# A change to a kernel

A Trainium2 kernel in raw Bass. Each change is traced through the code before it is run; then its result is given, and at the end why.

## The inputs

From the reference program:

~~~python
D_MODEL = 1024
BATCH = 1
SEQ = 512
DEPTH = 1
DEC_BATCH = 8
DEC_SEQ = 4
PAST_LEN = 4096
PAGE_SIZE = 128
MLSTM_WIDTH = D_MODEL // 2
MLSTM_HEADS = 4
MLSTM_DK = MLSTM_WIDTH // MLSTM_HEADS
MLSTM_DV = MLSTM_WIDTH // MLSTM_HEADS
CONV_WIDTH = D_MODEL - MLSTM_WIDTH
CONV_KERNEL = 31
CONV_GROUPS = 8
MIX_WIDTH = MLSTM_WIDTH + CONV_WIDTH
CHUNK = 64
IN_COLS = 4 * MLSTM_WIDTH + 2 * MLSTM_HEADS + 2 * CONV_WIDTH
PEER_HEADS = 8
N_KEYS = 128
N_EXPERTS = N_KEYS * N_KEYS
PEER_TOPK = 16
PEER_KEY_DIM = 256
PEER_HALF = PEER_KEY_DIM // 2
PEER_BLOCK = 256
EPS = 1e-6
kernel_name = 'hymba_mlstm_conformer_peer_step'
_drawn_inputs = setup_inputs
def setup_inputs(seed: int = 0) -> dict:
    key = jax.random.key(seed)
    ks = jax.random.split(key, 24)
    f32 = jnp.float32
    nrm = lambda k, s: jax.random.normal(k, s, dtype=f32)
    x_prompt = nrm(ks[0], (BATCH, SEQ, D_MODEL))
    x_sample = nrm(ks[1], (DEC_BATCH, DEC_SEQ, D_MODEL))
    state_C = 0.1 * nrm(ks[2], (DEPTH, DEC_BATCH, MLSTM_HEADS, MLSTM_DK, MLSTM_DV))
    state_n = 0.5 * nrm(ks[3], (DEPTH, DEC_BATCH, MLSTM_HEADS, MLSTM_DK))
    state_m = nrm(ks[4], (DEPTH, DEC_BATCH, MLSTM_HEADS))
    state_conv = 0.5 * nrm(ks[5], (DEPTH, DEC_BATCH, CONV_KERNEL - 1, CONV_WIDTH))
    norm_mix = 1.0 + 0.02 * nrm(ks[6], (DEPTH, D_MODEL))
    w_in = nrm(ks[7], (DEPTH, D_MODEL, IN_COLS)) * D_MODEL ** -0.5
    b_i = 0.1 * nrm(ks[8], (DEPTH, MLSTM_HEADS))
    b_f = 3.0 + 0.5 * nrm(ks[9], (DEPTH, MLSTM_HEADS))
    b_gates = jnp.concatenate([b_i, b_f], axis=-1)
    w_dw = nrm(ks[10], (DEPTH, CONV_KERNEL, CONV_WIDTH)) * CONV_KERNEL ** -0.5
    b_dw = 0.02 * nrm(ks[11], (DEPTH, CONV_WIDTH))
    gn_gain = 1.0 + 0.02 * nrm(ks[12], (DEPTH, CONV_WIDTH))
    gn_bias = 0.02 * nrm(ks[13], (DEPTH, CONV_WIDTH))
    w_out = nrm(ks[14], (DEPTH, MIX_WIDTH, D_MODEL)) * MIX_WIDTH ** -0.5
    norm_ffn = 1.0 + 0.02 * nrm(ks[15], (DEPTH, D_MODEL))
    w_query = nrm(ks[16], (DEPTH, D_MODEL, PEER_HEADS * PEER_KEY_DIM)) * D_MODEL ** -0.5
    keys1 = nrm(ks[17], (DEPTH, PEER_HEADS, N_KEYS, PEER_HALF)) * PEER_HALF ** -0.5
    keys2 = nrm(ks[18], (DEPTH, PEER_HEADS, N_KEYS, PEER_HALF)) * PEER_HALF ** -0.5
    u_experts = nrm(ks[19], (DEPTH, N_EXPERTS, D_MODEL)) * D_MODEL ** -0.5
    v_experts = 0.1 * nrm(ks[20], (DEPTH, N_EXPERTS, D_MODEL))
    norm_final = 1.0 + 0.02 * nrm(ks[21], (D_MODEL,))
    return {'x_prompt': x_prompt, 'x_sample': x_sample,
            'state_C': state_C, 'state_n': state_n, 'state_m': state_m, 'state_conv': state_conv,
            'norm_mix': norm_mix, 'w_in': w_in, 'b_gates': b_gates, 'w_dw': w_dw, 'b_dw': b_dw,
            'gn_gain': gn_gain, 'gn_bias': gn_bias, 'w_out': w_out, 'norm_ffn': norm_ffn,
            'w_query': w_query, 'keys1': keys1, 'keys2': keys2, 'u_experts': u_experts,
            'v_experts': v_experts, 'norm_final': norm_final}
def setup_inputs(seed=0):
    import zlib
    import numpy as np
    out = dict(_drawn_inputs(seed))
    spreads = {}
    factors = {'b_dw': 3.539, 'gn_gain': 5.921, 'gn_bias': 7.27, 'norm_ffn': 8.0, 'norm_final': 2.741}
    for name, (base, spread) in spreads.items():
        noise = np.random.default_rng([zlib.crc32(name.encode()), seed]).standard_normal(out[name].shape)
        drawn = base * np.exp(spread * noise) if base else spread * noise
        out[name] = __import__('jax').numpy.asarray(drawn.astype(out[name].dtype))
    for name, factor in factors.items():
        out[name] = (out[name] * factor).astype(out[name].dtype)
    return out
~~~

## The kernel

This version passes the check below. Parts that the changes do not touch are left out, as marked.

~~~python
import concourse.bass as bass
from concourse import mybir
from contextlib import ExitStack
D = 1024
KC = D // 128
SEQ, NB, NT = 512, 8, 4
NS = NB * NT
H = 4
CC = 4
TAPS = 31
HIST = TAPS - 1
QC = 16
PH = 8
TOPK = 16
PICKS = PH * TOPK
EPS = 1e-6
NEG = -1e30
LOW = -3e38
PAIRS = [(0, 1, 16, 0), (1, 1, 8, 16), (2, 1, 5, 24), (3, 1, 4, 29), (4, 1, 3, 33), (5, 3, 2, 36), (8, 8, 1, 42)]
CAND = 50
HITS = 8
TILES = [(NS, 0, 0), (128, NS, 0), (128, 0, 1), (128, 128, 1), (128, 256, 1)]
GROUPS = [(0, 1), (2, 3, 4)]
WIDTH = [NS + 128, 384]
GMAX = 384
XN_SLOT = [0, 1, 2, 3, 0]
N_IN, N_OUT = 24, 8
N_W = N_IN + N_OUT + QC
W_SLOTS = 4
KINDS_IN = [("g", c) if h == 0 else ("a", c) for c in range(CC) for h in range(2)] + \
           [(kind, c) for kind in "kqvo" for c in range(H)]
PAUSE = 18
U_SLOTS, V_SLOTS = 8, 4
N_PICK = [PICKS * NS // 128] + [PICKS] * 4
FIRST_PICK = [sum(N_PICK[:t]) for t in range(5)]
BLOCK = 8
LEAD = 4
def pp_jobs():
    jobs = []
    for g, tiles in enumerate(GROUPS):
        jobs += [("xT", t, half) for t in tiles for half in range(2)]
        jobs += [("gate_i", g), ("gate_f", g)]
        jobs += [("in", g, i) for i in range(N_IN)]
        jobs += [("mean", g, c) for c in range(CC)] + [("var", g, c) for c in range(CC)]
        for t in tiles:
            jobs += [("kTr", t), ("hT", t)]
        jobs += [("out", g, j) for j in range(N_OUT)]
        jobs += [("x2T", t, half) for t in tiles for half in range(2)]
        for c in range(QC):
            jobs += [("query", g, c), ("score", g, c)]
    return {name: n for n, name in enumerate(jobs)}
class Steps:
    def __init__(self, engine, sem):
        self.engine, self.sem, self.n = engine, sem, 0
    def __call__(self, ins):
        self.n += 1
        ins.then_inc(self.sem, 1)
    def done(self, but=0):
        if self.n - but > 0:
            self.engine.wait_ge(self.sem, self.n - but)
def build(nc, a, o):
    f32, u32 = mybir.dt.float32, mybir.dt.uint32
    ALU, ACT, AX = mybir.AluOpType, mybir.ActivationFunctionType, mybir.AxisListType
    ds = bass.ds
    J = pp_jobs()
    with ExitStack() as ctx:
        def sb(name, shape, dt=f32):
            return ctx.enter_context(nc.sbuf_tensor(name, shape, dt))
        def sem(name):
            return ctx.enter_context(nc.semaphore(name))
        def view(region_, at, **dims):
            n = 1
            for d in dims.values():
                n *= d
            flat = region_[:, at:at + n]
            if len(dims) == 1:
                return flat
            names = " ".join(dims)
            return flat.rearrange(f"p ({names}) -> p {names}", **dims)
        W = sb("w_ring", [128, W_SLOTS, KC, 128])
        x = sb("x_res", [128, 5, D])
        xn = sb("x_normed", [128, 4, D])
# ... lines 83 to 94 left out
        qry = mixT[:, 0:2, :]
        u_ring = sb("u_ring", [128, U_SLOTS * D])
        v_ring = sb("v_ring", [128, V_SLOTS * D])
        U = [u_ring[:, s * D:(s + 1) * D] for s in range(U_SLOTS)]
        V = [v_ring[:, s * D:(s + 1) * D] for s in range(V_SLOTS)]
# ... lines 100 to 102 left out
        BT = view(v_ring, 3136, h=H, n=NS)
# ... lines 104 to 110 left out
        kw = view(scratch, 1024, h=H, e=128)
        kwS = sigo[0:NS, 2, :, :]
        R = view(scratch, 1536, k=7, n=128)[0:4]
        lf = scratch[0:4, 1536:1536 + GMAX]
        topv = view(scratch, 0, c=QC, k=TOPK)
        topi = view(scratch, 256, c=QC, k=TOPK)
        topf = view(scratch, 512, c=QC, k=TOPK)
        cand = view(scratch, 768, h=PH, c=CAND)
        ceid = view(scratch, 1168, h=PH, c=CAND)
        best = view(scratch, 1568, h=PH, k=TOPK)
        pos = view(scratch, 1696, h=PH, k=TOPK)
        posf = view(scratch, 1824, h=PH, k=TOPK)
        hit = view(scratch, 1952, k=HITS, c=CAND)
        eid = scratch[:, 2352:2480]
        idx = sb("expert_idx", [128, 3, PICKS], u32)
        sub = sb("score_minus_max", [128, 2, PICKS])
        dots = sb("dots", [128, 2, PICKS])
        z = sb("z", [128, 2, PICKS])
        u_idx = sb("u_idx_now", [128, 2, BLOCK], u32)
        v_idx = sb("v_idx_now", [128, 2, BLOCK], u32)
        diag = sb("diag", [128, V_SLOTS, 128])
        ident = sb("ident", [128, 128])
        fold = sb("fold", [128, NS])
        halves = sb("halves", [128, 128])
        negP = sb("neg_prompt", [128, 128])
        negS = sb("neg_sample", [NS, NS])
        sel = sb("sel", [4, H, 128])
        bmask = sb("batch_mask", [NS, NB])
        ones = sb("ones", [128, 1])
        iota_i = sb("iota_i", [128, CAND], mybir.dt.int32)
        iota = sb("iota", [128, CAND])
        zero = sb("zero", [4, 1])
        keepS = sb("keep_sample", [4, NS])
        dropS = sb("drop_sample", [4, NS])
        eps = sb("eps", [128, 1])
        gmix = sb("gain_mix", [128, KC])
        wg = sb("w_gates", [128, KC, 2 * H])
        bi = sb("b_i", [4, 1])
        bf = sb("b_f", [4, 1])
# ... lines 150 to 163 left out
        den = sb("den", [128, H])
        ss = sb("sum_squares", [128, 3, 5])
        rstd = sb("rstd", [128, 3, 5])
        zsum = sb("z_sum", [128, PH])
        credit = sb("credit", [128, 2])
        pp = [ctx.enter_context(nc.psum_tensor(f"pp{i}", [128, 512], f32)) for i in range(2)]
        pa = [ctx.enter_context(nc.psum_tensor(f"pa{i}", [128, 512], f32)) for i in range(4)]
        yps = ctx.enter_context(nc.psum_tensor("y", [128, D], f32))
# ... lines 172 to 174 left out
        DEC, DA, DB, DN = 16, 48, 52, 84
        ld_x = [sem(f"ld_x{t}") for t in range(5)]
        ld_small, ld_keys, ld_state, ld_gains = sem("ld_small"), sem("ld_keys"), sem("ld_state"), sem("ld_gains")
        w_land = [sem(f"w_land{s}") for s in range(W_SLOTS)]
        consts = sem("consts")
        pp_full, pp_free = sem("pp_full"), [sem(f"pp_free{i}") for i in range(2)]
        sumsq1, rstd1, xs_ready = sem("sumsq1"), sem("rstd1"), sem("xs_ready")
        neg_f, log_f = sem("neg_f"), sem("log_f")
        u_ready, centred, squared, normed = sem("u_ready"), sem("centred"), sem("squared"), sem("normed")
        mix_c, conv_done, hist_ready = sem("mix_c"), sem("conv_done"), sem("hist_ready")
        rows_set, rows_exp = sem("rows_set"), sem("rows_exp")
        att_in, att_e, att_w, att_p = sem("att_in"), sem("att_e"), sem("att_w"), sem("att_p")
        att_b, att_a, att_c, att_done = sem("att_b"), sem("att_a"), sem("att_c"), sem("att_done")
        bt_copied, bt_back, vm_ready, cs_new, cs_added = (
            sem("bt_copied"), sem("bt_back"), sem("vm_ready"), sem("cs_new"), sem("cs_added"))
        hs_ready, den_read = sem("hs_ready"), sem("den_read")
        sumsq2, xn_ready = sem("sumsq2"), sem("xn_ready")
        spread_x = sem("spread_x")
        scores_read, picked = sem("scores_read"), sem("picked")
        u_land = [sem(f"u_land{s}") for s in range(U_SLOTS)]
        v_land = [sem(f"v_land{s}") for s in range(V_SLOTS)]
        u_free, v_done, diag_ready = sem("u_free"), sem("v_done"), sem("diag_ready")
        staged = sem("staged")
        z_act, z_ready = sem("z_act"), sem("z_ready")
        sumsq3, y_ready = sem("sumsq3"), sem("y_ready")
        out_s, out_p, out_y = sem("out_s"), sem("out_p"), sem("out_y")
        s_act, s_dve, s_pool = sem("s_act"), sem("s_dve"), sem("s_pool")
        N_CONST = 21
        def filled(eng, job):
            eng.wait_ge(pp_full, J[job] + 1)
        def evacuated(eng, job):
            eng.wait_ge(pp_free[J[job] % 2], J[job] // 2 + 1)
        def bank(job):
            return pp[J[job] % 2]
        def free(job):
            return pp_free[J[job] % 2]
        def weight_job(n):
            g, i = divmod(n, N_W)
            if i < N_IN:
                return "in", g, i
            return ("out", g, i - N_IN) if i < N_IN + N_OUT else ("query", g, i - N_IN - N_OUT)
        block = ctx.enter_context(nc.Block())
        @block.sync
        def _(sp):
            def load_x(t):
                rows = TILES[t][0]
                src = a["x_sample"] if t == 0 else a["x_prompt"][(t - 1) * 128:t * 128, :]
                sp.dma_start(x[0:rows, t, :], src).then_inc(ld_x[t], 16)
            def load_w(n):
                if n >= W_SLOTS:
                    sp.wait_ge(pp_full, J[weight_job(n - W_SLOTS)] + 1)
                sp.dma_start(W[:, n % W_SLOTS, :, :], a["w_all"][n % N_W]).then_inc(w_land[n % W_SLOTS], 16)
            load_x(0)
            load_x(1)
            sp.dma_start(gmix[:, :], a["gain_mix"]).then_inc(ld_small, 16)
            sp.dma_start(wg[:, :, :], a["w_gates"]).then_inc(ld_small, 16)
            sp.dma_start(bi[:, :], a["b_gates"][0:H, :]).then_inc(ld_small, 16)
            sp.dma_start(bf[:, :], a["b_gates"][H:2 * H, :]).then_inc(ld_small, 16)
            for n in range(W_SLOTS):
                load_w(n)
            for dst, name in ((wdw[:, :, :], "w_dw"), (bdw[:, :], "b_dw"), (gng[:, :], "gn_gain"),
                              (gnb[:, :], "gn_bias"), (m0[:, :], "state_m"), (nsm[:, :, :], "state_n"),
                              (us[:, :, :, 0:HIST], "conv_hist")):
                sp.dma_start(dst, a[name]).then_inc(ld_small, 16)
            for t in (2, 3, 4):
                load_x(t)
            sp.dma_start(Cs, a["state_C"]).then_inc(ld_state, 16)
            sp.dma_start(keys[:, :, :], a["keys_T"]).then_inc(ld_keys, 16)
            sp.dma_start(gain[:, :], a["norm_ffn"].broadcast_to([128, D])).then_inc(ld_gains, 16)
            for n in range(W_SLOTS, N_W):
                load_w(n)
            sp.wait_ge(u_ready, 2)
            sp.dma_start(o["conv_s"], us[:, :, :, NT:NT + HIST]).then_inc(out_s, 16)
            sp.wait_ge(cs_added, H)
            sp.dma_start(o["C_s"], Cs).then_inc(out_s, 16)
            sp.dma_start(o["n_s"], nsm[:, :, :]).then_inc(out_s, 16)
            sp.dma_start(o["m_s"], m0[:, :]).then_inc(out_s, 16)
            sp.wait_ge(xn_ready, 1)
            for s in range(1, 4):
                sp.dma_start(xn[NS * s:NS * (s + 1), 0, :], xn[0:NS, 0, :]).then_inc(spread_x, 16)
            for n in range(N_W, 2 * N_W - QC + W_SLOTS):
                load_w(n)
            sp.wait_ge(u_ready, 4)
            sp.dma_start(o["conv_p"], up[:, :, GMAX:GMAX + HIST]).then_inc(out_p, 16)
            sp.wait_ge(att_done, 5)
            sp.dma_start(o["C_p"], Cp[:, :, :]).then_inc(out_p, 16)
            sp.dma_start(o["n_p"], npr[:, :]).then_inc(out_p, 16)
            sp.dma_start(o["m_p"], mprev[:, :]).then_inc(out_p, 16)
            sp.wait_ge(xn_ready, 5)
            sp.dma_start(gain[:, :], a["norm_final"].broadcast_to([128, D])).then_inc(ld_gains, 16)
            for n in range(2 * N_W - QC + W_SLOTS, 2 * N_W):
                load_w(n)
            for t in range(5):
                sp.wait_ge(y_ready, t + 1)
                dst = o["y_s"] if t == 0 else o["y_p"][(t - 1) * 128:t * 128, :]
                sp.dma_start(dst, x[0:TILES[t][0], t, :]).then_inc(out_y, 16)
            sp.wait_ge(out_y, 16 * 5)
            sp.wait_ge(out_s, 16 * 4)
            sp.wait_ge(out_p, 16 * 4)
        @block.gpsimd
        def _(pool):
# ... lines 276 to 282 left out
            def const(ins):
                n_const[0] += 1
                ins.then_inc(consts, 1)
# ... lines 286 to 327 left out
            rings = {"u": (a["u_experts"], u_idx, U, U_SLOTS, u_land, u_free),
                     "v": (a["v_experts"], v_idx, V, V_SLOTS, v_land, v_done)}
            def gathers(*streams):
                n = len(streams)
                base = turns[0]
                blocks = streams[0][3] - streams[0][2]
                with pool.Fori(0, blocks // 2) as i:
                    for h in range(2):
                        for kind, t, lo, _ in streams:
                            src = idx[:, t % 3, :]
                            pool.tensor_copy(rings[kind][1][:, h, :],
                                             src[:, ds(i * 2 * BLOCK + (lo + h) * BLOCK, BLOCK)]).then_inc(staged, 1)
                        pool.wait_ge(staged, i * 2 * n + (base + (h + 1) * n))
                        for r in range(BLOCK):
                            for kind, t, lo, _ in streams:
                                table, now, ring, slots, land, freed = rings[kind]
                                s = r % slots
                                pool.wait_ge(freed, i * 2 * BLOCK + ((lo + h) * BLOCK + r + FIRST_PICK[t] + 1))
                                pool.nop(nofuse=True)
                                pool.indirect_dma_start(
                                    out=ring[s], out_offset=None, in_=table,
                                    in_offset=bass.IndirectOffsetOnAxis(ap=now[:, h, r:r + 1], axis=0)
                                ).then_inc(land[s], 16)
                turns[0] += n * blocks
            pool.wait_ge(out_s, 16 * 4)
            pool.wait_ge(picked, 1)
            gathers(("u", 0, 0, 4))
            gathers(("v", 0, 0, 4))
            pool.wait_ge(picked, 2)
            gathers(("u", 1, 0, 16))
            gathers(("v", 1, 0, LEAD))
            pool.wait_ge(picked, 3)
            gathers(("u", 2, 0, 16 - LEAD), ("v", 1, LEAD, 16))
            gathers(("u", 2, 16 - LEAD, 16))
            for t in range(2, 4):
                pool.wait_ge(picked, t + 2)
                gathers(("u", t + 1, 0, 16), ("v", t, 0, 16))
            gathers(("v", 4, 0, 16))
        @block.tensor
        def _(pe):
            def job(name):
                n = J[name]
                if n >= 2:
                    pe.wait_ge(pp_free[n % 2], n // 2)
                return pp[n % 2]
            def transposes(name, src, rows, cols_of, count):
                p = job(name)
                for i in range(count):
                    ins = pe.transpose(p[:, i * 128:i * 128 + rows], cols_of(src, i), ident[0:rows, 0:rows])
                ins.then_inc(pp_full, 1)
            def weights(n):
                pe.wait_ge(w_land[n % W_SLOTS], 16 * (n // W_SLOTS + 1))
                return W[:, n % W_SLOTS, :, :]
            def project(name, g, n, actT, rows_out):
                w = weights(n)
                p = job(name)
                if rows_out:
                    parts = [(i, TILES[t][0], TILES[t][1]) for i, t in enumerate(GROUPS[g])]
                else:
                    parts = [(0, 128, 0)]
                for i, rows, col in parts:
                    for k in range(KC):
                        if rows_out:
# ... lines 391 to 415 left out
            def project_inputs(g, chunks):
                for i in chunks:
                    project(("in", g, i), g, g * N_W + i, xnT, KINDS_IN[i][0] in "ov")
            def conv_stats(g):
                n = WIDTH[g]
                pe.wait_ge(conv_done, g + 1)
                for c in range(CC):
                    p = job(("mean", g, c))
                    pe.matmul(p[:, 0:n], halves[:, :], cv[:, c, 0:n], start=True, stop=True).then_inc(pp_full, 1)
                for c in range(CC):
                    pe.wait_ge(squared, CC * g + c + 1)
                    p = job(("var", g, c))
                    pe.matmul(p[:, 0:n], halves[:, :], ct[:, c, 0:n], start=True, stop=True).then_inc(pp_full, 1)
            def attention(t):
                rows, col, g = TILES[t]
# ... lines 431 to 489 left out
            def outputs(g):
                pe.wait_ge(mix_c, CC * (g + 1))
                for t in GROUPS[g]:
                    evacuated(pe, ("hT", t))
                for j in range(N_OUT):
                    project(("out", g, j), g, g * N_W + N_IN + j, mixT, True)
            def sample_states(h):
                pe.wait_ge(vm_ready, h + 1)
                if h:
                    pe.wait_ge(cs_added, h)
                for half in range(2):
                    pe.matmul(yps[:, half * 512:(half + 1) * 512], kwS[:, h, :],
                              vm[h % 2][0:NS, 4 * half:4 * half + 4, :].rearrange("p b e -> p (b e)"),
                              start=True, stop=True)
                pe.matmul(pS[:, DN + h * NB:DN + (h + 1) * NB], kwS[:, h, :], bmask[:, :],
                          start=True, stop=True).then_inc(cs_new, 1)
            def queries(g):
                for t in GROUPS[g]:
                    rows = TILES[t][0]
                    pe.wait_ge(xn_ready, t + 1)
                    for half in range(2):
                        transposes(("x2T", t, half), xn, rows,
                                   lambda s, i, t=t, half=half, rows=rows:
                                   s[0:rows, XN_SLOT[t], (4 * half + i) * 128:(4 * half + i + 1) * 128], 4)
# ... lines 514 to 518 left out
                for c in range(QC):
                    project(("query", g, c), g, g * N_W + N_IN + N_OUT + c, xnT, False)
                    p = job(("score", g, c))
                    evacuated(pe, ("query", g, c))
                    for i, t in enumerate(GROUPS[g]):
                        rows, col, _ = TILES[t]
                        low = c // 4 * NS if t == 0 else 0
                        ins = pe.matmul(p[low:low + rows, i * 128:(i + 1) * 128], qry[:, c % 2, col:col + rows], keys[:, c, :],
                                        start=True, stop=True)
                    ins.then_inc(pp_full, 1)
                    if g == 0 and 2 <= c < 2 + 2 * H and c % 2 == 0:
                        sample_states(c // 2 - 1)
            def experts(t):
                rows, _, g = TILES[t]
                if t:
                    pe.wait_ge(y_ready, t)
                for half in range(2):
                    pe.matmul(yps[0:rows, half * 512:(half + 1) * 512], ident[0:rows, 0:rows],
                              x[0:rows, t, half * 512:(half + 1) * 512], start=True, stop=True, skip_group_check=True)
                first = FIRST_PICK[t]
                with pe.Fori(0, N_PICK[t] // BLOCK) as i:
                    for r in range(BLOCK):
                        s = r % V_SLOTS
                        pe.wait_ge(v_land[s], i * (16 * BLOCK // V_SLOTS) + 16 * (first // V_SLOTS + r // V_SLOTS + 1))
                        pe.wait_ge(diag_ready, i * BLOCK + (first + r + 1))
                        for half in range(2):
                            ins = pe.matmul(yps[0:rows, half * 512:(half + 1) * 512], diag[:, s, 0:rows],
                                            V[s][:, half * 512:(half + 1) * 512], start=False, stop=True,
                                            skip_group_check=True)
                        ins.then_inc(v_done, 1)
            pe.wait_ge(consts, N_CONST)
            inputs(0)
            project_inputs(0, range(PAUSE, N_IN))
            evacuated(pe, ("in", 0, N_IN - 1))
            evacuated(pe, ("in", 0, N_IN - 2))
            conv_stats(0)
            attention(0)
            attention(1)
            outputs(0)
            queries(0)
            inputs(1)
            experts(0)
            project_inputs(1, range(PAUSE, N_IN))
# ... lines 562 to 571 left out
        def _(act):
            step = Steps(act, s_act)
            A = act.activation
            def norm1(g):
                for t in GROUPS[g]:
                    rows = TILES[t][0]
                    act.wait_ge(ld_x[t], 16)
                    step.done()
                    step(A(xn[0:rows, XN_SLOT[t] if g == 0 else 2, :], x[0:rows, t, :], ACT.Square, accum_out=ss[0:rows, 0, t:t + 1]))
                step.done()
                lo, hi = GROUPS[g][0], GROUPS[g][-1] + 1
                A(ss[:, 0, lo:hi], ss[:, 0, lo:hi], ACT.Sqrt, bias=eps[:, :], scale=1.0 / D).then_inc(sumsq1, 1)
            def scale_x(g):
                act.wait_ge(rstd1, g + 1)
                for t in GROUPS[g]:
                    rows = TILES[t][0]
                    dst = x4n if t == 4 else xn[0:rows, XN_SLOT[t], :]
                    if t == 4:
                        act.wait_ge(vm_ready, H)
                    A(dst, x[0:rows, t, :], ACT.Copy, scale=rstd[0:rows, 0, t:t + 1]).then_inc(xs_ready, 1)
            def spread_T(name, t, half, gain):
                rows, col, _ = TILES[t]
                job = (name, t, half)
                filled(act, job)
                if gain:
                    for i in range(4):
                        k = 4 * half + i
                        ins = A(xnT[:, k, col:col + rows], bank(job)[:, i * 128:i * 128 + rows], ACT.Copy, scale=gmix[:, k:k + 1])
                else:
                    ins = A(xnT[:, 4 * half:4 * half + 4, col:col + rows],
                            bank(job)[:, :].rearrange("p (i n) -> p i n", i=4)[:, :, 0:rows], ACT.Copy)
                ins.then_inc(free(job), 1)
            def inputs(g):
# ... lines 605 to 611 left out
                for at, (kind, bias) in enumerate((("gate_i", bi), ("gate_f", bf))):
                    job = (kind, g)
                    filled(act, job)
                    A(rowsIF[:, at, 0:n], bank(job)[0:H, 0:n], ACT.Identity, bias=bias[:, :]).then_inc(free(job), 1)
                if g == 0:
                    log_rows(0)
# ... lines 618 to 620 left out
            def log_rows(g):
                n = WIDTH[g]
                act.wait_ge(neg_f, g + 1)
                step(A(lf[:, 0:n], lf[:, 0:n], ACT.Exp))
                step.done()
                A(lf[:, 0:n], lf[:, 0:n], ACT.Ln, bias=1.0).then_inc(log_f, 1)
# ... lines 627 to 654 left out
            def exp_rows(t):
                rows = TILES[t][0]
                nb = NB if t == 0 else 1
                act.wait_ge(rows_set, t + 1)
                step(A(R[:, 3:6, 0:rows], R[:, 3:6, 0:rows], ACT.Exp))
                A(decR[:, 0:nb], decR[:, 0:nb], ACT.Exp).then_inc(rows_exp, 1)
            def mixer(g):
                n = WIDTH[g]
                for c in range(CC):
                    act.wait_ge(centred, CC * g + c + 1)
                    A(ct[:, c, 0:n], cv[:, c, 0:n], ACT.Square).then_inc(squared, 1)
                for c in range(CC):
                    job = ("var", g, c)
                    filled(act, job)
                    A(ct[:, c, 0:n], bank(job)[:, 0:n], ACT.Sqrt, bias=eps[:, :]).then_inc(free(job), 1)
                for c in range(CC):
                    act.wait_ge(normed, CC * g + c + 1)
                    A(mixT[:, CC + c, 0:n], cv[:, c, 0:n], ACT.Silu, bias=gnb[:, c:c + 1], scale=gng[:, c:c + 1]).then_inc(mix_c, 1)
                for t in GROUPS[g]:
                    rows, col, _ = TILES[t]
# ... lines 675 to 687 left out
                for t in GROUPS[g]:
# ... lines 689 to 691 left out
                    if t == 4:
                        act.wait_ge(u_free, U_SLOTS + N_PICK[0])
                    step(A(xn[0:rows, XN_SLOT[t], :], x[0:rows, t, :], ACT.Square, accum_out=ss[0:rows, 1, t:t + 1]))
                    step.done()
                    A(ss[0:rows, 1, t:t + 1], ss[0:rows, 1, t:t + 1], ACT.Sqrt, bias=eps[0:rows, :], scale=1.0 / D).then_inc(sumsq2, 1)
            def queries(g):
                n = WIDTH[g]
# ... lines 699 to 701 left out
                for c in range(QC):
# ... lines 703 to 707 left out
                    if g == 0:
                        part = slice(c // 4 * NS, (c // 4 + 1) * NS)
                        step(A(score[part, 0, c % 4, :], bank(job)[part, 0:128], ACT.Copy))
                        ins = A(score[:, 1, c, :], bank(job)[:, 128:256], ACT.Copy)
                    else:
                        ins = A(score[:, 0:3, c, :], bank(job)[:, 0:384].rearrange("p (t k) -> p t k", t=3), ACT.Copy)
                    ins.then_inc(free(job), 1)
            def gates(t):
                n = N_PICK[t]
                s = sub[:, t % 2, 0:n]
                act.wait_ge(u_free, U_SLOTS + FIRST_PICK[t] + n)
                step(A(s, s, ACT.Exp))
                A(dots[:, t % 2, 0:n], dots[:, t % 2, 0:n], ACT.Gelu).then_inc(z_act, 1)
            def diagonals(t):
                src = fold if t == 0 else ident
                w = NS if t == 0 else 128
                first = FIRST_PICK[t]
                act.wait_ge(z_ready, t + 1)
                with act.Fori(0, N_PICK[t] // BLOCK) as i:
                    for r in range(BLOCK):
                        act.wait_ge(v_done, i * BLOCK + (first + r + 1))
                        A(diag[:, r % V_SLOTS, 0:w], src[:, 0:w], ACT.Copy,
                          scale=z[:, t % 2, ds(i * BLOCK + r, 1)]).then_inc(diag_ready, 1)
            def final(t):
                rows = TILES[t][0]
                act.wait_ge(v_done, V_SLOTS + FIRST_PICK[t] + N_PICK[t])
                step(A(x[0:rows, t, :], yps[0:rows, :], ACT.Square, accum_out=ss[0:rows, 2, t:t + 1]))
                step.done()
                A(ss[0:rows, 2, t:t + 1], ss[0:rows, 2, t:t + 1], ACT.Sqrt, bias=eps[0:rows, :], scale=1.0 / D).then_inc(sumsq3, 1)
            act.wait_ge(consts, N_CONST)
            norm1(0)
            inputs(0)
            exp_rows(0)
            input_chunks(0, range(PAUSE, N_IN))
            norm1(1)
            mixer(0)
            queries(0)
            inputs(1)
            gates(0)
            log_rows(1)
            diagonals(0)
            final(0)
            exp_rows(2)
            input_chunks(1, range(PAUSE, N_IN))
            mixer(1)
# ... lines 753 to 760 left out
        def _(dve):
            step = Steps(dve, s_dve)
            def bc(ap, axis, shape):
                return ap.unsqueeze(axis).broadcast_to(shape)
            def conv(g, pair):
                if g == 0:
                    parts = [(us, slice(0, NS), True), (up, slice(NS, WIDTH[0]), False)]
                else:
                    parts = [(up, slice(0, GMAX), False)]
                for j in range(TAPS):
                    for c in (2 * pair, 2 * pair + 1):
# ... lines 772 to 784 left out
                if pair == 1:
                    step.done()
                    dve.nop(nofuse=True).then_inc(conv_done, 1)
            def root1(g):
                dve.wait_ge(sumsq1, g + 1)
                lo, hi = GROUPS[g][0], GROUPS[g][-1] + 1
                dve.reciprocal(rstd[:, 0, lo:hi], ss[:, 0, lo:hi]).then_inc(rstd1, 1)
            def mixer_first(g):
                n = WIDTH[g]
# ... lines 794 to 818 left out
            def group_norm(g):
                n = WIDTH[g]
                for c in range(CC):
# ... lines 822 to 824 left out
                    step.done()
                    dve.nop(nofuse=True).then_inc(centred, 1)
                    dve.nop(nofuse=True).then_inc(free(job), 1)
                for c in range(CC):
                    evacuated(dve, ("var", g, c))
# ... lines 830 to 871 left out
            def attention(t):
# ... lines 873 to 910 left out
                step.done()
                dve.tensor_tensor(den[0:rows, :], den[0:rows, :], pS[0:rows, DA:DA + H], ALU.add).then_inc(den_read, 1)
                step(dve.tensor_tensor(num[0:rows, :, :], num[0:rows, :, :],
                                       pA[0:rows, :].rearrange("p (h e) -> p h e", h=H), ALU.add))
# ... lines 915 to 926 left out
                if t == 0:
                    step.done()
                    dve.nop(nofuse=True).then_inc(att_done, 1)
                    return
                step(dve.tensor_tensor(npr[:, :], npr[:, :], dec[:, :], ALU.mult))
# ... lines 932 to 937 left out
                step.done()
                dve.nop(nofuse=True).then_inc(att_done, 1)
            def sample_states():
                def masked(h):
                    dve.tensor_tensor(vm[h % 2][0:NS], bc(v[0:NS, 0, h, :], 1, [NS, NB, 128]),
                                      bc(bmask[:, :], 2, [NS, NB, 128]), ALU.mult).then_inc(vm_ready, 1)
                masked(0)
                for h in range(H):
# ... lines 946 to 955 left out
                    dve.tensor_tensor(Cs[:, h, :, :].rearrange("p b e -> p (b e)"),
                                      Cs[:, h, :, :].rearrange("p b e -> p (b e)"), yps[:, :], ALU.add).then_inc(cs_added, 1)
            def residual(g, j):
                job = ("out", g, j)
                filled(dve, job)
                span = slice(j * 128, (j + 1) * 128)
                if g == 0:
                    step(dve.tensor_tensor(x[0:NS, 0, span], x[0:NS, 0, span], bank(job)[0:NS, 0:128], ALU.add))
                    ins = dve.tensor_tensor(x[:, 1, span], x[:, 1, span], bank(job)[:, 128:256], ALU.add)
                else:
                    ins = dve.tensor_tensor(x[:, 2:5, span], x[:, 2:5, span],
                                            bank(job)[:, 0:384].rearrange("p (t e) -> p t e", t=3), ALU.add)
                ins.then_inc(free(job), 1)
            def norm2(t):
                rows = TILES[t][0]
                dve.wait_ge(sumsq2, t + 1)
                step(dve.reciprocal(rstd[0:rows, 1, t:t + 1], ss[0:rows, 1, t:t + 1]))
                step.done()
                if t == 0:
                    dve.wait_ge(ld_gains, 16)
                dve.scalar_tensor_tensor(out=xn[0:rows, XN_SLOT[t], :], in0=x[0:rows, t, :], scalar=rstd[0:rows, 1, t:t + 1],
                                         in1=gain[0:rows, :], op0=ALU.mult, op1=ALU.mult).then_inc(xn_ready, 1)
            def top_lists(t, part):
                g = TILES[t][2]
                s = score[:, t - GROUPS[g][0]]
# ... lines 981 to 1001 left out
            def candidates(t):
# ... lines 1003 to 1037 left out
                step.done()
            def experts_of(t, part):
                half = N_PICK[t] // TOPK // 2
                for h in range(half * part, half * (part + 1)):
# ... lines 1042 to 1048 left out
                if part == 1:
                    dve.tensor_copy(idx[:, t % 3, 0:N_PICK[t]], eid[:, 0:N_PICK[t]]).then_inc(picked, 1)
                    dve.wait_ge(picked, t + 1)
            def routing(t):
                return ([lambda p=p: top_lists(t, p) for p in range(4 if t else 1)] + [lambda: candidates(t)] +
                        [lambda p=p: experts_of(t, p) for p in range(2)])
            def dot_products(t, lo, hi):
                first = FIRST_PICK[t]
                if t == 0:
                    dve.wait_ge(spread_x, 48)
                    dve.wait_ge(xn_ready, 1)
                with dve.Fori(lo, hi) as i:
                    for r in range(BLOCK):
                        dve.wait_ge(u_land[r], i * 16 + 16 * (first // BLOCK + 1))
                        dve.scalar_tensor_tensor(out=U[r], in0=U[r], scalar=1.0, in1=xn[:, XN_SLOT[t], :],
                                                 op0=ALU.mult, op1=ALU.mult,
                                                 accum_out=dots[:, t % 2, ds(i * BLOCK + r, 1)]).then_inc(u_free, 1)
            def half_block(t, block, half):
                first = FIRST_PICK[t] + block * BLOCK
                for r in range(4 * half, 4 * half + 4):
                    pick = block * BLOCK + r
                    dve.wait_ge(u_land[r], 16 * (first // BLOCK + 1))
                    dve.scalar_tensor_tensor(out=U[r], in0=U[r], scalar=1.0, in1=xn[:, XN_SLOT[t], :],
                                             op0=ALU.mult, op1=ALU.mult,
                                             accum_out=dots[:, t % 2, pick:pick + 1]).then_inc(u_free, 1)
            def gates(t):
                n = N_PICK[t]
                nh = n // TOPK
                s = sub[:, t % 2, 0:n].rearrange("p (h k) -> p h k", k=TOPK)
                zt = z[:, t % 2, 0:n]
                dve.wait_ge(z_act, t + 1)
                if t >= 2:
                    dve.wait_ge(diag_ready, FIRST_PICK[t - 1])
                step(dve.tensor_reduce(zsum[:, 0:nh], s, AX.X, ALU.add))
                step.done()
                step(dve.reciprocal(zsum[:, 0:nh], zsum[:, 0:nh]))
                step.done()
                step(dve.tensor_tensor(zt.rearrange("p (h k) -> p h k", k=TOPK), s, bc(zsum[:, 0:nh], 2, [128, nh, TOPK]), ALU.mult))
                step.done()
                dve.tensor_tensor(zt, zt, dots[:, t % 2, 0:n], ALU.mult).then_inc(z_ready, 1)
            def final(t):
                rows = TILES[t][0]
                dve.wait_ge(sumsq3, t + 1)
                if t == 0:
                    dve.wait_ge(ld_gains, 32)
                step(dve.reciprocal(rstd[0:rows, 2, t:t + 1], ss[0:rows, 2, t:t + 1]))
                step.done()
                dve.scalar_tensor_tensor(out=x[0:rows, t, :], in0=yps[0:rows, :], scalar=rstd[0:rows, 2, t:t + 1],
                                         in1=gain[0:rows, :], op0=ALU.mult, op1=ALU.mult).then_inc(y_ready, 1)
            dve.wait_ge(consts, N_CONST)
            dve.memset(credit[:, 0:1], 0.0).then_inc(u_free, U_SLOTS)
            dve.memset(credit[:, 1:2], 0.0).then_inc(v_done, V_SLOTS)
            root1(0)
            dve.wait_ge(ld_small, 16 * 11)
            mixer_first(0)
            root1(1)
            dve.tensor_copy(up[:, :, 0:HIST], up[:, :, 128:128 + HIST]).then_inc(hist_ready, 1)
            group_norm(0)
            for t in GROUPS[0]:
                attention(t)
            for j in range(N_OUT):
                residual(0, j)
            for t in GROUPS[0]:
                norm2(t)
            sample_states()
            for part in routing(0):
                part()
            lists, rest = routing(1)[0:4], routing(1)[4:]
            for part in lists:
                part()
            dot_products(0, 0, N_PICK[0] // BLOCK)
            for part in rest:
                part()
            gates(0)
            mixer_first(1)
            dot_products(1, 0, 1)
            group_norm(1)
            for i, t in enumerate(GROUPS[1]):
                attention(t)
                dot_products(1, i + 1, i + 2)
            for j in range(N_OUT):
                residual(1, j)
                half_block(1, 4 + j // 2, j % 2)
            for t in GROUPS[1]:
                norm2(t)
            final(0)
            lists, rest = routing(2)[0:4], routing(2)[4:]
            dot_products(1, 8, 11)
            lists[0]()
            dot_products(1, 11, 14)
            lists[1]()
            dot_products(1, 14, 16)
            gates(1)
            for part in lists[2:] + rest:
                part()
            for t in range(2, 5):
                parts = routing(t + 1) if t < 4 else []
                for i in range(8):
                    dot_products(t, 2 * i, 2 * i + 2)
                    if i < len(parts):
                        parts[i]()
                gates(t)
                final(t - 1)
            final(4)
def kernel(x_prompt, x_sample, state_C, state_n, state_m, state_conv, norm_mix, w_in, b_gates, w_dw, b_dw,
           gn_gain, gn_bias, w_out, norm_ffn, w_query, keys1, keys2, u_experts, v_experts, norm_final):
    import numpy as np
    import concourse.bacc as bacc
    from concourse.bass_utils import run_bass_kernel_spmd
    def chunks(w):
        k, n = w.shape
        return w.reshape(k // 128, 128, n // 128, 128).transpose(2, 1, 0, 3)
    w = H * 128
    wi = w_in[0]
    part = {"q": wi[:, 0:w], "k": wi[:, w:2 * w], "v": wi[:, 2 * w:3 * w], "o": wi[:, 3 * w:4 * w],
            "a": wi[:, 4 * w + 2 * H:4 * w + 2 * H + w], "g": wi[:, 4 * w + 2 * H + w:]}
    part = {name: chunks(p) for name, p in part.items()}
    w_all = np.concatenate([np.stack([part[kind][c] for kind, c in KINDS_IN]), chunks(w_out[0]), chunks(w_query[0])])
    chan = lambda p: p.reshape(CC, 128).T
    ins = {
        "x_sample": x_sample.reshape(NS, D), "x_prompt": x_prompt[0],
        "w_all": w_all,
        "w_gates": wi[:, 4 * w:4 * w + 2 * H].reshape(KC, 128, 2 * H).transpose(1, 0, 2),
        "b_gates": b_gates[0].reshape(2 * H, 1),
        "gain_mix": norm_mix[0].reshape(KC, 128).T,
        "w_dw": w_dw[0].reshape(TAPS, CC, 128).transpose(2, 1, 0),
        "b_dw": chan(b_dw[0]), "gn_gain": chan(gn_gain[0]), "gn_bias": chan(gn_bias[0]),
        "state_C": state_C[0].transpose(2, 1, 0, 3), "state_n": state_n[0].transpose(2, 1, 0), "state_m": state_m[0].T,
        "conv_hist": state_conv[0].reshape(NB, HIST, CC, 128).transpose(3, 2, 0, 1),
        "keys_T": np.stack([keys1[0], keys2[0]], axis=1).reshape(QC, 128, 128).transpose(2, 0, 1),
        "norm_ffn": norm_ffn[0:1], "norm_final": norm_final.reshape(1, D),
        "u_experts": u_experts[0], "v_experts": v_experts[0],
    }
    outs = {"y_p": (SEQ, D), "y_s": (NS, D), "C_p": (128, H, 128), "n_p": (128, H), "m_p": (H, 1),
            "conv_p": (128, CC, HIST), "C_s": (128, H, NB, 128), "n_s": (128, H, NB), "m_s": (H, NB),
            "conv_s": (128, CC, NB, HIST)}
    nc = bacc.Bacc("TRN2", target_bir_lowering=False, num_devices=1)
    ins = {name: np.ascontiguousarray(p) for name, p in ins.items()}
    a = {name: nc.dram_tensor(f"in_{name}", p.shape, mybir.dt.from_np(p.dtype), kind="ExternalInput").ap()
         for name, p in ins.items()}
    o = {name: nc.dram_tensor(f"out_{name}", shape, mybir.dt.float32, kind="ExternalOutput").ap()
         for name, shape in outs.items()}
    build(nc, a, o)
    res = run_bass_kernel_spmd(nc, [{f"in_{name}": p for name, p in ins.items()}], core_ids=[0]).results[0]
    r = {name: np.asarray(res[f"out_{name}"]) for name in outs}
    return (r["y_p"].reshape(1, SEQ, D), r["y_s"].reshape(NB, NT, D),
            np.ascontiguousarray(r["C_p"].transpose(1, 0, 2))[None, None],
            np.ascontiguousarray(r["n_p"].T)[None, None],
            r["m_p"].reshape(1, 1, H),
            np.ascontiguousarray(r["conv_p"].transpose(2, 1, 0)).reshape(1, 1, HIST, CC * 128),
            np.ascontiguousarray(r["C_s"].transpose(2, 1, 0, 3))[None],
            np.ascontiguousarray(r["n_s"].transpose(2, 1, 0))[None],
            np.ascontiguousarray(r["m_s"].T)[None],
            np.ascontiguousarray(r["conv_s"].transpose(2, 3, 1, 0)).reshape(1, NB, HIST, CC * 128))
~~~

## The check

Each version is built for the chip and then run in the instruction-level simulator with its race detector on. The run must end, and the outputs must be finite and agree with the reference within bounds. A version can fail by a data race, a semaphore race, a deadlock, NaN or inf, wrong values, a read of memory that it has not written, or a refusal by the build. The simulator fills memory that was never written with NaN and refuses most reads of bytes that still belong to an earlier tile.

## Change 1, to the kernel above

~~~diff
--- before.py
+++ after.py
@@ -34,7 +34,10 @@
 N_PICK = [PICKS * NS // 128] + [PICKS] * 4
 FIRST_PICK = [sum(N_PICK[:t]) for t in range(5)]
 BLOCK = 8
+LAST_PE, LAST_DVE = 12, 4
 LEAD = 4
+def pe_picks(t):
+    return N_PICK[t] * LAST_PE // 16 if t == 4 else N_PICK[t]
 def pp_jobs():
     jobs = []
     for g, tiles in enumerate(GROUPS):
@@ -126,8 +129,10 @@
         sub = sb("score_minus_max", [128, 2, PICKS])
         dots = sb("dots", [128, 2, PICKS])
         z = sb("z", [128, 2, PICKS])
+        acc = xn[:, 1, :]
         u_idx = sb("u_idx_now", [128, 2, BLOCK], u32)
         v_idx = sb("v_idx_now", [128, 2, BLOCK], u32)
+        last_idx = sb("v_idx_last", [128, 2 * BLOCK], u32)
         diag = sb("diag", [128, V_SLOTS, 128])
         ident = sb("ident", [128, 128])
         fold = sb("fold", [128, NS])
@@ -194,10 +199,11 @@
         u_land = [sem(f"u_land{s}") for s in range(U_SLOTS)]
         v_land = [sem(f"v_land{s}") for s in range(V_SLOTS)]
         u_free, v_done, diag_ready = sem("u_free"), sem("v_done"), sem("diag_ready")
-        staged = sem("staged")
+        staged, last_sum = sem("staged"), sem("last_sum")
         z_act, z_ready = sem("z_act"), sem("z_ready")
         sumsq3, y_ready = sem("sumsq3"), sem("y_ready")
         out_s, out_p, out_y = sem("out_s"), sem("out_p"), sem("out_y")
+        share = sem("share")
         s_act, s_dve, s_pool = sem("s_act"), sem("s_dve"), sem("s_pool")
         N_CONST = 21
         def filled(eng, job):
@@ -362,7 +368,28 @@
             for t in range(2, 4):
                 pool.wait_ge(picked, t + 2)
                 gathers(("u", t + 1, 0, 16), ("v", t, 0, 16))
-            gathers(("v", 4, 0, 16))
+            v_first, u_first = FIRST_PICK[4], FIRST_PICK[4] + N_PICK[4]
+            src = idx[:, 4 % 3, :]
+            with pool.Fori(0, N_PICK[4] // 16) as i:
+                n_pe, n_dve = 0, 0
+                for r in range(16):
+                    if r % BLOCK == 0:
+                        pool.wait_ge(u_free, i * LAST_DVE + (u_first + U_SLOTS - LAST_DVE // 2 + n_dve))
+                        pool.tensor_copy(last_idx[:, r:r + BLOCK], src[:, ds(i * 16 + r, BLOCK)]).then_inc(staged, 1)
+                        pool.wait_ge(staged, i * 2 + (turns[0] + r // BLOCK + 1))
+                    if r % 4 == 3:
+                        pool.wait_ge(u_free, i * LAST_DVE + (u_first + n_dve + 1 + U_SLOTS - LAST_DVE))
+                        out, land = U[n_dve], u_land[n_dve]
+                        n_dve += 1
+                    else:
+                        s = n_pe % V_SLOTS
+                        pool.wait_ge(v_done, i * LAST_PE + (v_first + n_pe + 1))
+                        out, land = V[s], v_land[s]
+                        n_pe += 1
+                    pool.nop(nofuse=True)
+                    pool.indirect_dma_start(
+                        out=out, out_offset=None, in_=a["v_experts"],
+                        in_offset=bass.IndirectOffsetOnAxis(ap=last_idx[:, r:r + 1], axis=0)).then_inc(land, 16)
         @block.tensor
         def _(pe):
             def job(name):
@@ -536,11 +563,12 @@
                     pe.matmul(yps[0:rows, half * 512:(half + 1) * 512], ident[0:rows, 0:rows],
                               x[0:rows, t, half * 512:(half + 1) * 512], start=True, stop=True, skip_group_check=True)
                 first = FIRST_PICK[t]
-                with pe.Fori(0, N_PICK[t] // BLOCK) as i:
-                    for r in range(BLOCK):
+                turn = LAST_PE if t == 4 else BLOCK
+                with pe.Fori(0, pe_picks(t) // turn) as i:
+                    for r in range(turn):
                         s = r % V_SLOTS
-                        pe.wait_ge(v_land[s], i * (16 * BLOCK // V_SLOTS) + 16 * (first // V_SLOTS + r // V_SLOTS + 1))
-                        pe.wait_ge(diag_ready, i * BLOCK + (first + r + 1))
+                        pe.wait_ge(v_land[s], i * (16 * turn // V_SLOTS) + 16 * (first // V_SLOTS + r // V_SLOTS + 1))
+                        pe.wait_ge(diag_ready, i * turn + (first + r + 1))
                         for half in range(2):
                             ins = pe.matmul(yps[0:rows, half * 512:(half + 1) * 512], diag[:, s, 0:rows],
                                             V[s][:, half * 512:(half + 1) * 512], start=False, stop=True,
@@ -723,15 +751,20 @@
                 w = NS if t == 0 else 128
                 first = FIRST_PICK[t]
                 act.wait_ge(z_ready, t + 1)
-                with act.Fori(0, N_PICK[t] // BLOCK) as i:
-                    for r in range(BLOCK):
-                        act.wait_ge(v_done, i * BLOCK + (first + r + 1))
+                turn = LAST_PE if t == 4 else BLOCK
+                with act.Fori(0, pe_picks(t) // turn) as i:
+                    for r in range(turn):
+                        pick = r + r // 3 if t == 4 else r
+                        act.wait_ge(v_done, i * turn + (first + r + 1))
                         A(diag[:, r % V_SLOTS, 0:w], src[:, 0:w], ACT.Copy,
-                          scale=z[:, t % 2, ds(i * BLOCK + r, 1)]).then_inc(diag_ready, 1)
+                          scale=z[:, t % 2, ds(i * (16 if t == 4 else BLOCK) + pick, 1)]).then_inc(diag_ready, 1)
             def final(t):
                 rows = TILES[t][0]
-                act.wait_ge(v_done, V_SLOTS + FIRST_PICK[t] + N_PICK[t])
-                step(A(x[0:rows, t, :], yps[0:rows, :], ACT.Square, accum_out=ss[0:rows, 2, t:t + 1]))
+                act.wait_ge(v_done, V_SLOTS + FIRST_PICK[t] + pe_picks(t))
+                if t == 4:
+                    act.wait_ge(last_sum, 1)
+                src = acc if t == 4 else yps
+                step(A(x[0:rows, t, :], src[0:rows, :], ACT.Square, accum_out=ss[0:rows, 2, t:t + 1]))
                 step.done()
                 A(ss[0:rows, 2, t:t + 1], ss[0:rows, 2, t:t + 1], ACT.Sqrt, bias=eps[0:rows, :], scale=1.0 / D).then_inc(sumsq3, 1)
             act.wait_ge(consts, N_CONST)
@@ -1086,6 +1119,21 @@
                 step(dve.tensor_tensor(zt.rearrange("p (h k) -> p h k", k=TOPK), s, bc(zsum[:, 0:nh], 2, [128, nh, TOPK]), ALU.mult))
                 step.done()
                 dve.tensor_tensor(zt, zt, dots[:, t % 2, 0:n], ALU.mult).then_inc(z_ready, 1)
+            def last_rows():
+                dve.memset(acc, 0.0).then_inc(share, 1)
+                dve.wait_ge(z_ready, 5)
+                land = (FIRST_PICK[4] + N_PICK[4]) // U_SLOTS
+                with dve.Fori(0, N_PICK[4] // 16) as i:
+                    for r in range(LAST_DVE):
+                        dve.wait_ge(u_land[r], i * 16 + 16 * (land + 1))
+                        dve.wait_ge(share, i * LAST_DVE + (r + 1))
+                        dve.scalar_tensor_tensor(out=acc, in0=U[r], scalar=z[:, 0, ds(i * 16 + 4 * r + 3, 1)],
+                                                 in1=acc, op0=ALU.mult, op1=ALU.add).then_inc(share, 1)
+                        dve.wait_ge(share, i * LAST_DVE + (r + 2))
+                        dve.nop(nofuse=True).then_inc(u_free, 1)
+                dve.wait_ge(v_done, V_SLOTS + FIRST_PICK[4] + pe_picks(4))
+                dve.wait_ge(share, 1 + N_PICK[4] * LAST_DVE // 16)
+                dve.tensor_tensor(acc, acc, yps[:, :], ALU.add).then_inc(last_sum, 1)
             def final(t):
                 rows = TILES[t][0]
                 dve.wait_ge(sumsq3, t + 1)
@@ -1093,7 +1141,8 @@
                     dve.wait_ge(ld_gains, 32)
                 step(dve.reciprocal(rstd[0:rows, 2, t:t + 1], ss[0:rows, 2, t:t + 1]))
                 step.done()
-                dve.scalar_tensor_tensor(out=x[0:rows, t, :], in0=yps[0:rows, :], scalar=rstd[0:rows, 2, t:t + 1],
+                src = acc if t == 4 else yps
+                dve.scalar_tensor_tensor(out=x[0:rows, t, :], in0=src[0:rows, :], scalar=rstd[0:rows, 2, t:t + 1],
                                          in1=gain[0:rows, :], op0=ALU.mult, op1=ALU.mult).then_inc(y_ready, 1)
             dve.wait_ge(consts, N_CONST)
             dve.memset(credit[:, 0:1], 0.0).then_inc(u_free, U_SLOTS)
@@ -1143,12 +1192,15 @@
                 part()
             for t in range(2, 5):
                 parts = routing(t + 1) if t < 4 else []
-                for i in range(8):
-                    dot_products(t, 2 * i, 2 * i + 2)
-                    if i < len(parts):
-                        parts[i]()
+                at = 0
+                for part, end in zip(parts, (2, 3, 5, 7, 8, 10, 11)):
+                    dot_products(t, at, end)
+                    part()
+                    at = end
+                dot_products(t, at, N_PICK[t] // BLOCK)
                 gates(t)
                 final(t - 1)
+            last_rows()
             final(4)
 def kernel(x_prompt, x_sample, state_C, state_n, state_m, state_conv, norm_mix, w_in, b_gates, w_dw, b_dw,
            gn_gain, gn_bias, w_out, norm_ffn, w_query, keys1, keys2, u_experts, v_experts, norm_final):
~~~

### Trace

1. The diff, hunk by hunk.
- Constants `LAST_PE, LAST_DVE = 12, 4`; `pe_picks(4)` = 128·12//16 = 96.
- `acc = xn[:, 1, :]`, an alias; new SBUF tensor `last_idx` [128, 16] u32, 64 bytes a partition.
- New semaphores `last_sum`, `share`.
- Pool: `gathers(("v", 4, 0, 16))` becomes an 8-trip loop of 16 gathers, 12 into `V`, 4 into `U[0..3]`; touches `last_idx`, `staged`, `u_free`, `v_done`, `u_land`, `v_land`.
- PE `experts(4)` and ACT `diagonals(4)`: 8 trips of 12; the `z` column is `i*16 + r + r//3`.
- ACT `final(4)` waits on `last_sum`, reads `acc`.
- DVE `last_rows` accumulates 32 picks into `acc`, then adds `yps`; DVE `final(4)` reads `acc`.
- DVE tail: new block boundaries for `dot_products`.

2. Constants. `N_PICK` = [32, 128, 128, 128, 128], `FIRST_PICK` = [0, 32, 160, 288, 416]; `v_first` = 416, `u_first` = 544. After all dot products `u_free` = 8 + 544 = 552, and `last_rows` raises it to 584. `v_done` is 4 + 416 = 420 after tile 3 and ends at 420 + 96 = 516. `turns[0]` = 4+4+16+4+24+4+32+32 = 120. The removed `gathers` call took its `staged` and `v_done` waits with it; steps 4 to 6 test the replacements.

3. Pick split. Pool sends r = 3, 7, 11, 15 to `U[0..3]`; DVE scales `U[r]` by column `i*16 + 4r + 3`, the same four. ACT's `r + r//3` for r = 0..11 gives 0,1,2,4,5,6,8,9,10,12,13,14, the order of `n_pe`. `z[:, 0]` equals `t % 2` for t = 4, and `idx[:, 1]` equals `4 % 3`. All 128 picks are counted once.

4. `staged`. The wait is `2i + 120 + r//8 + 1`: 121, 122 in trip 0, 135, 136 in trip 7. One copy is issued before each wait, so a single increment meets it. `idx[:, 1]` is covered by the earlier `pool.wait_ge(picked, t + 2)` = 5.

5. `U` slots. The gather wait is `4i + 544 + n_dve + 5`. Trip 0 asks 549..552: count 549 = 8 + 541 means pick 540 is read, beyond picks 536..539, the last dot products in `U[0..3]`. Trip 1, `n_dve` 0, asks 553, the first `nop` increment of `last_rows`. Is the `nop` a completion signal? The Trainium skill, "PSUM — Partial Sum Buffer", says a trailing nop alone is not; here `dve.wait_ge(share, i * LAST_DVE + (r + 2))` stands before it and is met only by the completion of that accumulate (`share` = 1 after the memset, 4i + r + 2 after it). Trip 7 asks 577..580, below 584. `u_land[r]` holds 16·68 after 68 blocks; `land` = 68, so DVE waits 16·69 + 16i, one gather in flight per slot.

6. `V` slots. Pool waits `12i + 417 + n_pe`: 417 first, 512 last, below 516. With the credit of 4 this means the matmul four picks earlier, same slot since 12 % 4 = 0, is complete. PE waits `v_land[s]` at `48i + 16·(104 + r//4 + 1)`: each slot had 104 landings, gains 3 a trip. `diag_ready` at `12i + 417 + r` matches ACT's 12 increments a trip, and ACT's `v_done` wait frees `diag[:, r % 4]` alike.

7. Is `last_idx` overwritten while a gather of the previous trip still reads its index? The guard is `u_free >= 4i + 550 + n_dve`.
- r = 0, trip i: `4i + 550` = 552 + 4(i−1) + 2, so DVE has consumed `U[0]`, `U[1]` of trip i−1, the gathers at r = 3 and r = 7. Columns 3 and 7 are ordered through `u_land` and `u_free`.
- Columns 0, 1, 2, 4, 5, 6 fed `V` gathers with `n_pe` 0..5. The last `v_done` wait of trip i−1 is at r = 14, `n_pe` = 11: `12(i−1) + 428`, which is 420 + 8, so PE has finished picks `n_pe` 0..7 of that trip, each after its `v_land`. The first half is closed.
- r = 8, trip i: `n_dve` = 2, wait `4i + 552`, all four `U` rows of trip i−1 consumed: columns 11, 15. Columns 8, 9, 10, 12, 13, 14 fed `n_pe` 6..11 of trip i−1. The wait at r = 6 of trip i, `n_pe` = 5, is `12i + 422` = 420 + 12i + 2, so every PE pick of trip i−1 is done. The second half is closed too.
Each index read is therefore behind a full DMA completion count, with no appeal to queue order. Trip 0 has no earlier reader.

8. Deadlock in trip 0: r = 0 needs 550 and r = 8 needs 552, both supplied by `dot_products(4, ...)`, whose gathers were issued earlier. DVE then runs `gates(4)` and `final(3)`, which needs `v_done` 420 from tile 3 gathers already issued. `last_rows` needs r = 3, which follows waits 417..419. PE starts tile 4 after `y_ready` 4, given before `last_rows`. In trip 1, r = 0 needs rows r = 3, 7 of trip 0, already issued. The calls of `experts(4)`, `diagonals(4)` and ACT's `final(4)` are in lines left out. No cycle shows.

9. `acc` memset against earlier users of `xn[:, 1]`. `XN_SLOT` gives it to tile 1. DVE's `dot_products(1, ...)` read it, each incrementing `u_free`; ACT `gates(1)` waits `u_free` ≥ 8+32+128, and DVE waits `z_act`, so these reads are complete. PE's `x2T` transposes of tile 1 precede later matmuls whose `v_done` leads through `sumsq3` to DVE `final(3)`. ACT's and DVE's writes of the slot precede `xn_ready`, on which those transposes waited. Tiles 2, 3, 4 use slots 2, 3, 0. `x4n` is defined in lines left out; its use is in the input phase, far upstream. The memset writes the bytes before the first accumulate, ordered by `share >= r + 1`.

10. Reads in `last_rows`. `dve.wait_ge(z_ready, 5)` covers DVE's own write of `z`; ACT only reads that slot. The final add waits `v_done` ≥ 516, its last value, and `share` ≥ 33 = 1 + 32. It has one PSUM input across two banks, as `Cs + yps[:, :]` does; the Trainium skill, "Advanced Engine Details and Errata", says trn2 can read several banks in one instruction. ACT no longer reads `yps` for tile 4, so no bank conflict arises. `yps` holds `x` plus 96 picks, `acc` the other 32.

11. `final(4)`. ACT waits `last_sum` 1, squares `acc` into `x[:, 4]`; PE's read of `x[:, 4]` completed before `v_done` 516. DVE waits `sumsq3` 5, then writes `x`. All SBUF operands start at partition 0; a `ds` pointer scalar at a register offset is fp32 in SBUF.

12. Tail reorder. `routing` gives 7 parts and 7 ends; blocks run 0-2, 2-3, 3-5, 5-7, 7-8, 8-10, 10-11, 11-16, some of a single trip like `dot_products(1, 0, 1)`. For t = 4 `parts` is empty and 0..16 runs whole. `idx[:, (t+1) % 3]` is now written after block 10 rather than 13. Its earlier reader is the staging of tile t−2's v indices. For t = 3 that is `("v", 1, LEAD, 16)`, for t = 2 tile 0; both were staged and awaited on `staged` before Pool issued the tile t gathers that DVE has waited for. `sub[:, (t+1) % 2]` was last read in `gates(t−1)`, followed by `step.done()`. Bodies of `top_lists`, `candidates`, `experts_of` are left out; their mutual order is unchanged.

13. Weighing. No fault was found in the printed lines. The riskiest new access is the copy into `last_idx`, closed by the `u_free` wait for the `U` columns and by `pool.wait_ge(v_done, i * LAST_PE + (v_first + n_pe + 1))` for the `V` columns. Remaining risk lies in register use in the longer Pool loop and in the omitted routing bodies. The version is expected to pass.

Verdict before the run: it passes the check (chance of passing: 80 in 100).

### Result

The version passed the check.

## Why change 1 passed

A near version failed with a data race:

~~~text
RaceCondition: Single-core race (core 0)
WRITE(v_idx_last) without proper synchronization with prior op READ(v_idx_last) that updates v_land0 to 1712, but this WRITE only waited on v_land0 >= 1696.
Prior Instruction I-1978 :  PL DMACopy out=[dt.float32@v_ring_set:[[4096, 128], [1, 1024]]] in=[dt.float32@in_v_experts_set:[[1024, 16384], [1, 1024]], dt.uint32@v_idx_last_set+10:[[16, 128], [1, 1]], R[Pool_last_index_1976]] queue=qPoolDynamic mode=Copy oob_is_err=True cce_op=AluOpType.bypass single_packet=False ant_dge_precooked=False  update:S[v_land0]+=16
[cut]
~~~

From that version to this one:

~~~diff
--- before.py
+++ after.py
@@ -372,9 +372,10 @@
             src = idx[:, 4 % 3, :]
             with pool.Fori(0, N_PICK[4] // 16) as i:
-                pool.tensor_copy(last_idx[:, 0:8], src[:, ds(i * 16, 8)]).then_inc(staged, 1)
-                pool.tensor_copy(last_idx[:, 8:16], src[:, ds(i * 16 + 8, 8)]).then_inc(staged, 1)
-                pool.wait_ge(staged, i * 2 + (turns[0] + 2))
                 n_pe, n_dve = 0, 0
                 for r in range(16):
+                    if r % BLOCK == 0:
+                        pool.wait_ge(u_free, i * LAST_DVE + (u_first + U_SLOTS - LAST_DVE // 2 + n_dve))
+                        pool.tensor_copy(last_idx[:, r:r + BLOCK], src[:, ds(i * 16 + r, BLOCK)]).then_inc(staged, 1)
+                        pool.wait_ge(staged, i * 2 + (turns[0] + r // BLOCK + 1))
                     if r % 4 == 3:
                         pool.wait_ge(u_free, i * LAST_DVE + (u_first + n_dve + 1 + U_SLOTS - LAST_DVE))
~~~

The riskiest place is the refill of `last_idx`, which the previous trip's gathers read as their offset. The message gives the rule: the write must follow the completion increment of the gather that read the column.

The near version copied both halves at the top of the trip. Its message names column 10 (`v_idx_last_set+10`): r = 10, `n_pe` = 8, slot 0. `v_land0` stands at 16·104 = 1664 after tile 3; picks 0, 4, 8 of trip 0 raise it to 1680, 1696, 1712. The last `v_done` wait of trip 0 (r = 14, `n_pe` = 11) is 428 = 420 + 8, covering picks 0..7, so only 1696. The message is cut before it names the writer, but only the `last_idx[:, 8:16]` copy writes column 10, and 1696 places it at the top of trip 1.

Here `if r % BLOCK == 0` delays that copy to r = 8, behind `pool.wait_ge(v_done, i * LAST_PE + (v_first + n_pe + 1))` at r = 6. In trip 1 that is 434, past the 432 that ends trip 0's picks, each of which PE took after its `v_land` wait. The first half needs picks 0..5, inside 428.

The added `u_free` wait (4i + 550, then 4i + 552) covers columns 3, 7 and 11, 15. The printed message does not name them; removing that wait alone is not run, nor is the chip.

The trace in hindsight. The forecast was right. Step 7 decided it: it tied each half of `last_idx` to the `v_done` and `u_free` counts, and its 428 is exactly the bound behind the near version's 1696.

Step 4's values 121..136 assume `turns[0]` starts at 0, which is set in left-out lines. Step 8 rested on unprinted calls of `experts(4)`, `diagonals(4)` and ACT's `final(4)`, step 9 on the unseen `x4n`, step 12 on the unseen routing bodies. Step 10 leaned partly on the passing `Cs + yps[:, :]`. The pass settles step 13's doubts: the longer Pool loop builds, and the reordered routing shows no race in the simulator.

To carry over. When a loop refills an index buffer that indirect gathers read, check column by column that a wait before the copy implies the full landing count of the previous trip's gather on that column. For a refill at the top of a trip, the ring-slot waits of the previous trip trail by the ring depth, so they cover its early columns at most, and none where the trip issues no more gathers into the ring than it has slots.
